# A change to a kernel

A Trainium2 kernel in Tile. Each change is traced through the code before it is run; then its result is given, and at the end why.

## The inputs

From the reference program:

~~~python
D_MODEL = 1024
BATCH = 1
SEQ = 512
DEPTH = 2
CHUNK = 64
Q_BLOCK = 128
ROPE_THETA = 10000.0
LN_EPS = 1e-5
RMS_EPS = 1e-6
A_HEADS = 8
A_HEAD_DIM = 64
IDX_HEADS = 4
IDX_DIM = 64
TOPK_MAX = 256
B_HEADS = 8
B_NOPE = 64
B_ROPE = 32
B_V = 64
B_Q_RANK = 384
B_KV_RANK = 256
C_HEADS = 16
C_HEAD_DIM = D_MODEL // C_HEADS
D_FF = 2816
CONV_WIDTH = 3
EVEN_IN_SIZES = (A_HEADS * A_HEAD_DIM, A_HEAD_DIM, A_HEAD_DIM, IDX_HEADS * IDX_DIM, IDX_DIM, IDX_HEADS, B_Q_RANK, B_KV_RANK, B_ROPE)
EVEN_IN_DIM = sum(EVEN_IN_SIZES)
EVEN_OUT_DIM = A_HEADS * A_HEAD_DIM + B_HEADS * B_V
N_EVEN = (DEPTH + 1) // 2
N_ODD = DEPTH // 2
DEEPNORM_ALPHA = (2 * DEPTH) ** 0.25
DEEPNORM_BETA = (8 * DEPTH) ** -0.25
kernel_name = 'hybrid_dsa_mla_stickbreak_convffn_deepnorm'
_drawn_inputs = setup_inputs
def setup_inputs(seed: int = 0) -> dict:
    key = jax.random.key(seed)
    ks = iter(jax.random.split(key, 23))
    D = D_MODEL
    def nrm(shape, scale):
        return jax.random.normal(next(ks), shape, jnp.float32) * scale
    x = nrm((BATCH, SEQ, D), 1.0)
    c = nrm((BATCH, D), 1.0)
    offsets = jax.random.randint(next(ks), (BATCH, 1), 0, 64, dtype=jnp.int32) * CHUNK
    positions = (offsets + jnp.arange(SEQ, dtype=jnp.int32)[None, :]).astype(jnp.int32)
    return {
        'x': x,
        'c': c,
        'positions': positions,
        'mod_w': nrm((DEPTH, D, 6 * D), 0.1 * D ** -0.5),
        'mod_b': nrm((DEPTH, 6 * D), 0.02),
        'ln_mix_g': 1.0 + nrm((DEPTH, D), 0.02),
        'ln_mix_b': nrm((DEPTH, D), 0.02),
        'ln_ffn_g': 1.0 + nrm((DEPTH, D), 0.02),
        'ln_ffn_b': nrm((DEPTH, D), 0.02),
        'ev_w_in': nrm((N_EVEN, D, EVEN_IN_DIM), D ** -0.5),
        'ev_idx_k_g': 1.0 + nrm((N_EVEN, IDX_DIM), 0.02),
        'ev_idx_k_b': nrm((N_EVEN, IDX_DIM), 0.02),
        'ev_q_norm_g': 1.0 + nrm((N_EVEN, B_Q_RANK), 0.02),
        'ev_kv_norm_g': 1.0 + nrm((N_EVEN, B_KV_RANK), 0.02),
        'ev_w_uq': nrm((N_EVEN, B_Q_RANK, B_HEADS * (B_NOPE + B_ROPE)), B_Q_RANK ** -0.5),
        'ev_w_ukv': nrm((N_EVEN, B_KV_RANK, B_HEADS * (B_NOPE + B_V)), B_KV_RANK ** -0.5),
        'ev_w_out': nrm((N_EVEN, EVEN_OUT_DIM, D), DEEPNORM_BETA * EVEN_OUT_DIM ** -0.5),
        'od_w_qkv': nrm((N_ODD, D, 3 * C_HEADS * C_HEAD_DIM), D ** -0.5),
        'od_w_out': nrm((N_ODD, C_HEADS * C_HEAD_DIM, D), DEEPNORM_BETA * (C_HEADS * C_HEAD_DIM) ** -0.5),
        'ffn_w_up': nrm((DEPTH, D, 2 * D_FF), D ** -0.5),
        'ffn_conv_w': nrm((DEPTH, CONV_WIDTH, D_FF), CONV_WIDTH ** -0.5),
        'ffn_conv_b': nrm((DEPTH, D_FF), 0.02),
        'ffn_w_down': nrm((DEPTH, D_FF, D), DEEPNORM_BETA * D_FF ** -0.5),
    }
def setup_inputs(seed=0):
    import zlib
    import numpy as np
    out = dict(_drawn_inputs(seed))
    spreads = {}
    factors = {'mod_b': 2.793,
     'ev_idx_k_g': 8.0,
     'ev_idx_k_b': 8.0,
     'ev_q_norm_g': 8.0,
     'ev_kv_norm_g': 8.0,
     'ffn_conv_b': 8.0}
    for name, (base, spread) in spreads.items():
        noise = np.random.default_rng([zlib.crc32(name.encode()), seed]).standard_normal(out[name].shape)
        drawn = base * np.exp(spread * noise) if base else spread * noise
        out[name] = __import__('jax').numpy.asarray(drawn.astype(out[name].dtype))
    for name, factor in factors.items():
        out[name] = (out[name] * factor).astype(out[name].dtype)
    return out
~~~

## The kernel

This version passes the check below. Parts that the changes do not touch are left out, as marked.

~~~python
import heapq
import math
from contextlib import ExitStack
import numpy as np
import concourse.bass as bass
import concourse.tile as tile
from concourse import mybir
from concourse._compat import with_exitstack
from concourse.masks import make_identity
F32 = mybir.dt.float32
F32R = mybir.dt.float32r
BF16 = mybir.dt.bfloat16
I32 = mybir.dt.int32
AF = mybir.ActivationFunctionType
ALU = mybir.AluOpType
PSUM = bass.MemoryType.PSUM
P = 128
D = 1024
S = 512
NT = S // P
KD = D // P
FF = 2816
NF = FF // P
AH, IH, BH, CH = 8, 4, 8, 16
ROUNDS = min(256, S // 4) // 8
ALPHA = 4.0 ** 0.25
LN_EPS = 1e-5
RMS_EPS = 1e-6
BIG = 1.0e30
NEG = -1.0e38
MARK = -3.0e38
B_SCALE = 96.0 ** -0.5
TWO_PI_PARTS = []
# ... lines 34 to 39 left out
MAGIC = 1.5 * 2.0 ** 23
PI_IN = 3.1415925
ENGINES = ("tensor", "vector", "scalar", "gpsimd", "sync")
WRITES = ("out", "accum_out")
DMA_RATE = 360.0
DMA_START = 1200.0
DMA_DONE = 980.0
DMA_AHEAD = 3000.0
PE_WINDOW = 4096.0 / 1.2
HOP = {
# ... lines 50 to 56 left out
TABLES = {
# ... lines 58 to 60 left out
PORT_WAITS = {"two ports": ("read", "write"), "two inputs": ("read",), "read": ("two ports", "two inputs"), "write": ("two ports",)}
# ... lines 62 to 64 left out
class Plan:
    def __init__(self, nc):
        self.nc = nc
        self.ops = []
        self.tiles = {}
        self.order = []
        self.table = None
        self.table_ops = []
        self.table_before = []
        self.bias = 0.0
        self.tol = 600.0
        for e in ENGINES:
            setattr(self, e, _Engine(self, e))
        self.either = _Either(self, -200.0)
        self.lazy = _Either(self, -1020.0)
    def tile(self, pool, shape, dt, tag, name, bufs):
        ap = pool.tile(shape, dt, tag=tag, name=name, bufs=bufs)
        free = 1
        for s in shape[1:]:
            free *= s
        nbytes = free * mybir.dt.size(dt)
        self.tiles[ap.tensor.name] = {"tag": tag, "bufs": bufs, "bytes": nbytes, "ops": 0, "log": [],
                                      "psum": pool is self.psum, "first": None}
        return ap
    def region(self, ap, t):
        size = mybir.dt.size(ap.dtype)
        dims = list(ap.ap)
        row = t["bytes"]
# ... lines 93 to 123 left out
        op.tiles = set()
        acc = []
# ... lines 126 to 141 left out
        for name, t, r, full, write in acc:
# ... lines 143 to 145 left out
        for name, t, r, full, write in acc:
# ... lines 147 to 172 left out
    def price(self, op):
        a, kw, fn = op.args, op.kw, op.fn
        op.nbytes = 0
        op.work = 0.0
# ... lines 177 to 182 left out
        srcs = [x for x in list(a[1:]) + list(kw.values()) if isinstance(x, bass.AP)]
        size = lambda x: math.prod(c for _, c in list(x.ap)[1:])
        psum = lambda x: self.tiles.get(x.tensor.name, {}).get("psum", False)
        if fn == "dma_start":
            op.nbytes = n * list(out.ap)[0][1] * mybir.dt.size(out.dtype)
            return 60.0 if op.eng == "sync" else 100.0
        if op.eng == "tensor":
            if fn == "transpose":
                op.work = 107.0
                return 109.0
            lhs, rhs = kw["lhsT"], kw["rhs"]
            op.work = size(rhs) * (1.6667 if lhs.dtype == F32 else 0.4167)
            if lhs.dtype == BF16:
                return max(op.work + 2.5, 56.0)
            if lhs.dtype == F32:
                return max(op.work + 2.5, size(lhs) * 1.6667)
            return max(op.work + (13.0 if size(lhs) > 64 else 7.0), size(lhs) * 0.859)
        if op.eng == "scalar":
            c = 0.833 * n + (50.0 if psum(srcs[0]) else 92.0)
            small = sum(1 for x in srcs[1:] if size(x) == 1)
            return c + 93.0 * small + (93.0 if kw.get("accum_out") is not None else 0.0)
        if op.eng == "vector":
            small = 61.0 * sum(1 for x in srcs[1:] if size(x) == 1) if fn in ("tensor_scalar", "scalar_tensor_tensor") and n > 1 else 0.0
            if fn in ("max", "match_replace", "bn_stats", "tensor_reduce", "bn_aggr"):
                n = max(size(srcs[-1] if fn != "tensor_reduce" else srcs[0]), n)
# ... lines 208 to 274 left out
        def wake(g):
            if head[g] < len(fifo[g]) and free[g]:
                for j in waiting.pop(fifo[g][head[g]], []):
                    offer(j)
# ... lines 279 to 282 left out
        def port_free(i, e):
            k = self.port(ops[i], e)
            return max((held.get(j, 0.0) for j in PORT_WAITS.get(k, ())), default=0.0)
# ... lines 286 to 288 left out
        def fill(e):
            while pend[e] and (pend[e][0][0] <= clock[e] or issued[pend[e][0][1]]):
                _, i = heapq.heappop(pend[e])
                if not issued[i]:
                    heapq.heappush(avail[e], (ops[i].prio, i))
            while avail[e] and issued[avail[e][0][1]]:
                heapq.heappop(avail[e])
        def worth(i, e):
            op = ops[i]
            if not op.alts:
                return True
            now = clock[e]
            mine = now + op.alts[e][3] + margin(op, e)
            for f, alt in op.alts.items():
                if f != e:
                    ahead = sum(cost_on(j, f) for p, j in avail[f] if p < op.prio and not issued[j])
                    if max(now, clock[f]) + ahead + alt[3] + margin(op, f) < mine:
                        return False
            return True
        def margin(op, e):
            return (op.gain if e == "gpsimd" else 0.0) + (960.0 if e == "vector" and op.first == "scalar" else 0.0)
        def cost_on(j, f):
            return ops[j].alts[f][3] if ops[j].alts else ops[j].cost
        window, busy, warm = [0], [0.0], [False]
        def pe_time(op):
            w = int(op.start // PE_WINDOW)
            while window[0] < w:
                if warm[0]:
                    warm[0] = busy[0] > 0.41 * PE_WINDOW
                else:
                    warm[0] = busy[0] > 0.76 * PE_WINDOW
                window[0] += 1
                busy[0] = 0.0
            t = op.cost if warm[0] else max(op.cost, 2.0 * op.work)
            busy[0] += op.work if warm[0] else 2.0 * op.work
            return t
# ... lines 325 to 398 left out
    def emit(self):
        for i in self.schedule():
            op = self.ops[i]
            getattr(getattr(self.nc, op.eng), op.fn)(*op.args, **op.kw)
class _Either:
    def __init__(self, plan, gain):
        self.plan, self.gain = plan, gain
    def add(self, *alts):
        op = self.plan.record(*alts[0])
        op.alts = {}
        for eng, fn, args, kw in alts:
            op.eng, op.fn, op.args, op.kw = eng, fn, args, kw
            op.alts[eng] = (fn, args, kw, self.plan.price(op))
        op.eng, op.fn, op.args, op.kw = alts[0]
        op.first, op.gain = op.eng, self.gain
        return op
    def scale(self, out, src, by):
        ts = ("tensor_scalar", (out, src, by, 0.0, ALU.mult, ALU.add), {})
        return self.add(("gpsimd", *ts), ("vector", *ts), ("scalar", "mul", (out, src, by), {}))
    def norm(self, x, mean, scale, bias):
        return self.add(
            ("scalar", "activation", (x, x, AF.Identity), {"bias": bias, "scale": scale}),
            ("vector", "tensor_scalar", (x, x, mean, scale, ALU.subtract, ALU.mult), {}))
    def square(self, out, src):
        tt = ("tensor_tensor", (out, src, src, ALU.mult), {})
        return self.add(("scalar", "activation", (out, src, AF.Square), {}), ("vector", *tt), ("gpsimd", *tt))
    def copy(self, out, src):
        return self.add(("scalar", "copy", (out, src), {}), ("vector", "tensor_copy", (out, src), {}))
    def __getattr__(self, fn):
        def call(*args, **kw):
            return self.add(("vector", fn, args, kw), ("gpsimd", fn, args, kw))
        return call
class Parts:
    def __init__(self, aps, width):
        self.aps, self.width = aps, width
    def __getitem__(self, key):
        rows, part, cols = key
        n, lo = divmod(cols.start, self.width)
        return self.aps[part][n][rows, lo:lo + cols.stop - cols.start]
class _Engine:
    def __init__(self, plan, eng):
        self.plan, self.eng = plan, eng
    def __getattr__(self, fn):
        def call(*args, **kw):
            return self.plan.record(self.eng, fn, args, kw)
        return call
@with_exitstack
def tile_trunk(ctx: ExitStack, tc: tile.TileContext, t: dict):
    nc = Plan(tc.nc)
    sb = ctx.enter_context(tc.tile_pool(name="sb", bufs=1))
    ps = ctx.enter_context(tc.tile_pool(name="ps", bufs=1, space=PSUM))
    nc.psum = ps
    count = [0]
    BUFS = {
# ... lines 453 to 455 left out
    def tl(tag, shape, dt=F32):
        count[0] += 1
        return nc.tile(sb, shape, dt, tag, f"{tag}_{count[0]}", BUFS[tag])
    def const(name, shape, dt=F32):
        return nc.tile(sb, shape, dt, name, name, 1)
    small_n = [0]
    def small(shape, dt=F32, tag="sm", bufs=8):
        count[0] += 1
        return nc.tile(sb, shape, dt, tag, f"{tag}_{count[0]}", bufs)
    BANKS = {"mm": 2, "sc": 3, "tr": 2, "md": 1}
    def bank(tag):
        count[0] += 1
        return nc.tile(ps, [P, S], F32, tag, f"{tag}_{count[0]}", BANKS[tag])
    def mm():
        return bank("mm")
    def hl():
        return tl("hl", [P, S], F32R)[:], tl("hl", [P, S], F32R)[:]
    def f32(ap):
        return ap.bitcast(F32)
    def mm3(out, terms, start=True, stop=True):
        n = len(terms)
        for i, (lh, ll, rh, rl) in enumerate(terms):
            nc.tensor.matmul(out, lhsT=lh, rhs=rh, start=start and i == 0, stop=False)
            nc.tensor.matmul(out, lhsT=lh, rhs=rl, start=False, stop=False)
            nc.tensor.matmul(out, lhsT=ll, rhs=rh, start=False, stop=stop and i == n - 1)
    def sub(eng, out, a, b):
        eng.tensor_tensor(out, a, b, ALU.subtract)
    def split(out_hi, out_lo, src, eng=nc.either):
        eng.copy(out_hi, src)
        sub(eng, out_lo, src, f32(out_hi))
    def split_ps(out_hi, out_lo, src):
        nc.scalar.copy(out_hi, src)
        sub(nc.vector, out_lo, src, f32(out_hi))
    def split_heads(tiles, src):
        for hh, x in enumerate(tiles):
            nc.scalar.copy(x[0:64, 0, :], src[64 * hh:64 * hh + 64, :])
        for hh, x in enumerate(tiles):
            nc.tensor.matmul(src[:], lhsT=minus(slice(0, 64), 1 - hh), rhs=x[0:64, 0, :], start=False, stop=True, skip_group_check=True)
        for hh, x in enumerate(tiles):
            nc.scalar.copy(x[0:64, 1, :], src[64 * hh:64 * hh + 64, :])
    def load_w(src, cols, eng=nc.lazy, tag="whl"):
        if tag == "whl":
            w = [tl(tag, [P, 2, S], F32R) for _ in range((cols + S - 1) // S)]
            w = Parts([[x[:, part, :] for x in w] for part in range(2)], S)
        else:
            n = 2 if tag == "hl" else 1
            shape = [P, S] if tag == "hl" else [P, D]
            w = Parts([[tl(tag, shape, F32R)[:] for _ in range(n)] for _ in range(2)], shape[1])
        for lo in range(0, cols, S):
            hi = min(lo + S, cols)
            raw = tl("raw", [P, S])
            nc.sync.dma_start(raw[:, :hi - lo], src(lo, hi))
            split(w[:, 0, lo:hi], w[:, 1, lo:hi], raw[:, :hi - lo], eng)
        return w
    def cols_of(src):
        return lambda lo, hi: src[:, lo:hi]
    ident = const("ident", [P, P])
    make_identity(tc.nc, ident)
    identb = const("identb", [P, P], BF16)
    nc.vector.tensor_copy(identb[:], ident[:])
    ones = const("ones", [P, P])
    nc.vector.memset(ones[:], 1.0)
    scr = tl("t2", [P, S])
    nc.gpsimd.memset(scr[:, 0:P], -1.0)
    nc.gpsimd.memset(scr[:, P:2 * P], -1.0)
    nc.gpsimd.affine_select(scr[:, P:2 * P], scr[:, P:2 * P], [[-1, P]], ALU.is_ge, 0.0, base=0, channel_multiplier=1)
    negs = const("negs", [P, 15, 64], F32R)
    nc.scalar.copy(negs[:, 0:4, :].rearrange("p a b -> p (a b)"), scr[:, 0:2 * P])
    negones = negs[:, 0:2, :].rearrange("p a b -> p (a b)")
    negtri = negs[:, 2:4, :].rearrange("p a b -> p (a b)")
    nc.gpsimd.memset(scr[:, 2 * P:3 * P], 0.0)
    nc.vector.tensor_scalar(scr[:, 3 * P:4 * P], ident[:], -1.0, None, ALU.mult)
    nc.scalar.copy(negs[:, 12:15, :].rearrange("p a b -> p (a b)"), scr[:, 5 * 64:8 * 64])
    minus = lambda rows, lo: negs[rows, 12 + lo:14 + lo, :].rearrange("p a b -> p (a b)")
    nhalf = const("nhalf", [P, 8])
    nc.vector.memset(nhalf[:], -0.5)
    halfpi = const("halfpi", [P, 1])
    nc.vector.memset(halfpi[:], math.pi / 2)
    cT = const("cT", [P, KD])
    nc.sync.dma_start(cT[:], t["cT"])
    ca = const("ca", [P, KD])
    nc.scalar.activation(ca[:], cT[:], AF.Silu)
    mbT = const("mbT", [P, 12, KD])
    lnT = const("lnT", [P, 8, KD])
    sm_in = const("sm_in", [P, 16])
    A_col = [const(f"A{i}", [P, KD]) for i in range(4)]
    B_col = [const(f"B{i}", [P, KD]) for i in range(4)]
    nc.scalar.dma_start(sm_in[:], t["sm_in"])
    nc.bias = 500.0
    posi = tl("mraw", [P, S], I32)
    nc.sync.dma_start(posi[:], t["pos"].broadcast_to((P, S)))
    posf = tl("mraw", [P, S])
    nc.vector.tensor_copy(posf[:], posi[:])
    tabs = []
    for i in range(2):
# ... lines 551 to 555 left out
        for part in TWO_PI_PARTS:
# ... lines 557 to 560 left out
        nc.scalar.activation(n[:], r[:], AF.Abs)
        nc.scalar.activation(tab[:, 0, :], n[:], AF.Sin, bias=halfpi[:], scale=-1.0)
        tabs.append(tab)
    nc.bias = 0.0
    h = tl("h", [P, KD, 2, S], F32R)
    first = [bank(g) for g in ["sc", "sc", "tr", "tr", "mm", "sc", "mm"]]
    cs = bank("md")
    MV_SPLIT = 6
    for k in range(KD):
        m0 = [tl("y", [P, 4, 256]) for _ in range(2)]
        for i in range(2):
            nc.sync.dma_start(m0[i][:], t["m0"][k, :, 4 * i:4 * i + 4, :])
        xa = tl("xres", [P, 2, S])
        xk = xa[:, 0, :]
        nc.sync.dma_start(xk, t["xT"][:, k, :])
        if k == 0:
            nc.scalar.dma_start(mbT[:], t["mbT"])
        w = load_w(cols_of(t["wina"][k]), 896)
        nc.bias = -150.0
        acc = xa[:, 1, :].rearrange("p (a b) -> p a b", a=2)
        row = lambda r: m0[r // 4][:, r % 4, :]
        for r in range(MV_SPLIT, 8):
            nc.scalar.mul(row(r), row(r), ca[:, r:r + 1])
            if r > MV_SPLIT:
                nc.gpsimd.tensor_tensor(acc[:, 1, :], row(r), acc[:, 1, :] if r > MV_SPLIT + 1 else row(MV_SPLIT), ALU.add)
        nc.vector.scalar_tensor_tensor(acc[:, 0, :], row(0), ca[:, 0:1], acc[:, 1, :], ALU.mult, ALU.add)
        for r in range(1, MV_SPLIT):
            nc.vector.scalar_tensor_tensor(acc[:, 0, :], row(r), ca[:, r:r + 1], acc[:, 0, :], ALU.mult, ALU.add)
        for i in range(2):
            nc.tensor.matmul(cs[:, 2 * k + i:2 * k + i + 1], lhsT=acc[:, 0, i * P:(i + 1) * P], rhs=ones[:, 0:1], start=True, stop=True)
        nc.vector.scalar_tensor_tensor(A_col[0][:, k:k + 1], cs[:, 2 * k + 1:2 * k + 2], 1.0, mbT[:, 1, k:k + 1], ALU.add, ALU.add)
        nc.vector.tensor_tensor(B_col[0][:, k:k + 1], cs[:, 2 * k:2 * k + 1], mbT[:, 0, k:k + 1], ALU.add)
        hk = tl("t2", [P, S])
        nc.vector.tensor_scalar(hk[:], xk, A_col[0][:, k:k + 1], B_col[0][:, k:k + 1], ALU.mult, ALU.add)
        split(h[:, k, 0, :], h[:, k, 1, :], hk[:])
        nc.bias = 0.0
        for n in range(7):
            c = slice(n * P, (n + 1) * P)
            mm3(first[n][:], [(w[:, 0, c], w[:, 1, c], h[:, k, 0, :], h[:, k, 1, :])], start=k == 0, stop=k == KD - 1)
    nc.sync.dma_start(lnT[:], t["lnT"])
    def rope(x1, x2, parts, evac=True):
        a, b, c, d = [tl("t2", [P, S]) for _ in range(4)]
        top = parts[-1][1]
        if evac:
            nc.either.copy(b[:], x1[:])
            nc.either.copy(c[:], x2[:])
        for lo, hi, tb in parts:
            rr = slice(lo, hi)
            cos, sin = tb[rr, 0, :], tb[rr, 1, :]
            if evac:
                nc.either.tensor_tensor(a[rr, :], b[rr, :], cos, ALU.mult)
                nc.either.tensor_tensor(d[rr, :], c[rr, :], sin, ALU.mult)
                nc.either.tensor_tensor(c[rr, :], c[rr, :], cos, ALU.mult)
                nc.either.tensor_tensor(b[rr, :], b[rr, :], sin, ALU.mult)
            else:
                nc.either.tensor_tensor(a[rr, :], x1[rr, :], cos, ALU.mult)
                nc.either.tensor_tensor(b[rr, :], x2[rr, :], sin, ALU.mult)
                nc.either.tensor_tensor(c[rr, :], x2[rr, :], cos, ALU.mult)
                nc.either.tensor_tensor(d[rr, :], x1[rr, :], sin, ALU.mult)
        if evac:
            b, d = d, b
        nc.either.tensor_tensor(a[:top, :], a[:top, :], b[:top, :], ALU.subtract)
        nc.either.tensor_tensor(c[:top, :], c[:top, :], d[:top, :], ALU.add)
        return a, c
    def stack_heads(r1, r2, out, scale=1.0):
        for pr in range(2):
            nat = tl("t2", [P, S])
# ... lines 628 to 640 left out
    iq = [hl(), hl()]
    stack_heads(r1, r2, iq)
    k12 = [tl("t2", [P, S]) for _ in range(2)]
    nc.scalar.copy(k12[0][:], first[2][:])
    nc.scalar.copy(k12[1][:], first[3][:])
    rk1, rk2 = rope(first[2], first[3], [(0, 64, tabs[0]), (64, P, tabs[1])])
    va = negs[:, 4:12, :].rearrange("p (a b) c -> p a b c", a=2)
    iwt = const("iwt", [P, NT, IH])
    ikn = tl("t2", [P, NT, 2, 32])
    mv = small([P, NT, 2], tag="mv4", bufs=1)
    kts = []
    for tp in range(2):
        kt = bank("sc")
        kts.append(kt)
        for j in range(2):
# ... lines 656 to 666 left out
    for tt in range(NT):
# ... lines 668 to 678 left out
    def dup_key(a, b):
        nat = tl("t2", [P, S])
        for i in range(2):
            nc.sync.dma_start(nat[64 * i:64 * i + 32, :], a)
            nc.sync.dma_start(nat[64 * i + 32:64 * i + 64, :], b)
        o = tl("qk", [P, 2, S], F32R)
        split(o[:, 0, :], o[:, 1, :], nat[:])
        return o
    ik = dup_key(ri1[0:32, :], ri2[0:32, :])
    def stacked_qk(outs, st, qs, key, n):
        for hh in range(2):
            nc.tensor.matmul(outs[hh], lhsT=st[hh][:, qs], rhs=key[:, 0, :n], start=True, stop=False)
        for hh in range(2):
            hr = slice(64 * hh, 64 * hh + 64)
            nc.tensor.matmul(outs[hh], lhsT=st[hh][hr, qs], rhs=key[hr, 1, :n], start=False, stop=True)
# ... lines 694 to 697 left out
    def evac_lat(i, o):
        nc.scalar.copy(lat[i], o[:])
    evac_lat(0, first[6])
    stack_heads(r1, r2, qa[0:2], 0.125)
    big_a = tl("row", [P, D])
    big_b = tl("row", [P, D])
    slots = {
        1: (big_a[:, 768:1024], big_b[:, 576:704]),
        2: (big_b[:, 0:384], big_b[:, 384:576]),
        3: (big_a[:, 0:512], big_a[:, 512:768]),
    }
    TOPK_BIAS, MOD_BIAS = 1500.0, 1560.0
    masks = []
    for b in range(1, NT):
        n = (b + 1) * P
        qs = slice(b * P, (b + 1) * P)
        score, mask = slots[b]
        mask = mask.bitcast(BF16)
        for pr in range(IH // 2):
            outs = [bank("sc" if pr == 0 else "tr") for _ in range(2)]
            stacked_qk([o[:, :n] for o in outs], iq[pr], qs, ik, n)
            for hh in range(2):
# ... lines 720 to 727 left out
        nc.bias = TOPK_BIAS
# ... lines 729 to 734 left out
        nc.bias = 0.0
        masks.append(mask)
    mask0 = nc.tile(sb, [P, P], BF16, "mask", "mask0", 1)
# ... lines 738 to 746 left out
    def proj(src, tag="mm"):
        w = load_w(cols_of(src), D)
        o = bank(tag)
        mm3(o[:], [(w[:, 0, k * P:(k + 1) * P], w[:, 1, k * P:(k + 1) * P], h[:, k, 0, :], h[:, k, 1, :]) for k in range(KD)])
        return o
    LATE_BANKS = ["mm", "mm", "md", "mm", "mm", "mm"]
    def lat_proj(i):
        o = proj(t["winb"][i - 1], LATE_BANKS[i - 1])
        evac_lat(i, o)
    def rms(idx, n_feat, scale=1.0):
        m = len(idx)
        sq = []
        col = bank("md")
        room = tl("y", [P, 2, S])
        room = [room[:, 0, :], room[:, 1, :], lat32[2][:, 1, :]]
        for j, i in enumerate(idx):
# ... lines 763 to 765 left out
            sq.append(q)
        for tt in range(NT):
            for j in range(m):
                nc.tensor.matmul(col[:, tt:tt + 1], lhsT=sq[j][:, tt * P:(tt + 1) * P], rhs=ones[:, 0:1], start=j == 0, stop=j == m - 1)
        rs = small([P, NT], tag="rs4", bufs=2)
        nc.vector.tensor_scalar(rs[:], col[:, :NT], 1.0 / n_feat, RMS_EPS, ALU.mult, ALU.add)
        nc.gpsimd.tensor_tensor(rs[:], rs[:], nhalf[:, :NT], ALU.pow)
        bc = bank("md")
        rbs = room[0]
        for tt in range(NT):
            rb = rbs[:, tt * P:(tt + 1) * P]
            nc.vector.tensor_scalar(rb, ones[:], rs[:, tt:tt + 1], scale, ALU.mult, ALU.mult)
            nc.tensor.matmul(bc[:, tt * P:(tt + 1) * P], lhsT=rb, rhs=ident[:], start=True, stop=True)
        out = tl("mraw", [P, S])
        nc.scalar.copy(out[:], bc[:])
        return out
    def late_queries():
        q2 = [proj(t["winb"][i], LATE_BANKS[i]) for i in (4, 5)]
        x = tl("y", [P, 2, S])
        for i in range(2):
            nc.either.copy(x[:, i, :], q2[i][:])
        return [x[:, i, :] for i in range(2)]
    nc.tol = 600.0
    for what in [3, 4, "k", 1, 2, "q", "p"]:
        if what in (1, 2, 3, 4):
# ... lines 791 to 801 left out
    nc.bias = 2300.0
    r1, r2 = rope(q2[0], q2[1], full64, False)
    stack_heads(r1, r2, qa[2:4], 0.125)
    nc.bias = 0.0
    mod_bank = ["md"]
    def mod_acc(l, part, half, init):
        shared = l == 0 and part in (2, 4)
        acc = tl("acc", [P, S])
        cols = slice(part * D + half * S, part * D + (half + 1) * S)
        if init:
            nc.gpsimd.memset(acc[:], 0.0)
            nc.sync.dma_start(acc[0:1, :], t["mod_b"][l:l + 1, cols])
        for r in range(KD):
            m = tl("mraw", [P, S])
            nc.sync.dma_start(m[:], t["mod_w"][l, r * P:(r + 1) * P, cols])
            if shared:
                if r == 0 and not init:
                    nc.lazy.scale(acc[:], m[:], ca[:, 0:1])
                else:
                    nc.lazy.scale(m[:], m[:], ca[:, r:r + 1])
                    nc.lazy.tensor_tensor(acc[:], acc[:], m[:], ALU.add)
            elif r == 0 and not init:
                nc.vector.tensor_scalar(acc[:], m[:], ca[:, 0:1], None, ALU.mult)
            else:
                nc.vector.scalar_tensor_tensor(acc[:], m[:], ca[:, r:r + 1], acc[:], ALU.mult, ALU.add)
        return acc
    def mod_cols(dst):
        l, sub_i = dst // 2, dst % 2
        lng, lnb = lnT[:, 2 * dst - 2, :], lnT[:, 2 * dst - 1, :]
        got = {}
        for what in (1, 0):
            part = 3 * sub_i + what
            c = small([P, KD], tag="mc", bufs=4)
            for half in range(2):
                acc = mod_acc(l, part, half, False)
                yield
                o = bank(mod_bank[0])
                for j in range(4):
                    nc.tensor.matmul(o[:, j:j + 1], lhsT=acc[:, j * P:(j + 1) * P], rhs=ones[:, 0:1], start=j == 0, stop=j == 3, skip_group_check=True)
                ks = slice(4 * half, 4 * half + 4)
                nc.vector.tensor_tensor(c[:, ks], o[:, :4], mbT[:, 6 * l + part, ks], ALU.add)
                yield
            got[what] = c
        sc, sh = got[1], got[0]
        nc.vector.tensor_scalar(sc[:], sc[:], 1.0, None, ALU.add)
        nc.vector.tensor_tensor(A_col[dst][:], sc[:], lng, ALU.mult)
        nc.vector.tensor_tensor(sc[:], sc[:], lnb, ALU.mult)
        nc.vector.tensor_tensor(B_col[dst][:], sc[:], sh[:], ALU.add)
    gates = {}
    def mod_gate(i):
        l, sub_i = i // 2, i % 2
        g = tl("gate", [P, D])
        gates[i] = g
        for half in range(2):
            acc = mod_acc(l, 3 * sub_i + 2, half, True)
            yield
            o = bank(mod_bank[0])
            nc.tensor.matmul(o[:], lhsT=ones[:], rhs=acc[:], start=True, stop=True)
            nc.scalar.activation(g[:, half * S:(half + 1) * S], o[:], AF.Identity, bias=ones[:, 0:1])
            yield
    def drain(gens):
        for g in gens:
            for _ in g:
                pass
    def chain(*gens):
        for g in gens:
            yield from g
    nc.tol = 0.0
    nc.bias = MOD_BIAS
    drain([mod_gate(0), mod_cols(1)])
    nc.bias = 0.0
    yT = [None] * 8
    y_tags = ["y"] * 8
    def ytile(k):
        if yT[k] is None:
            x = tl(y_tags[k], [P, 2, S], F32R)
            yT[k] = x[:, 0, :], x[:, 1, :]
        return yT[k]
    w = load_w(cols_of(t["wv"]), D)
    vb = []
    for tt in range(NT):
# ... lines 883 to 923 left out
    def values_pair(o, b, pts, parts):
        qs = slice(b * P, (b + 1) * P)
        for hh in (1, 0):
            out = o[:, qs] if hh else o[0:64, qs]
            mm3(out, [(vh, vl, pts[hh][0][:, j * P:(j + 1) * P], pts[hh][1][:, j * P:(j + 1) * P]) for j, (vh, vl) in enumerate(parts(hh)) if j <= b])
    for pr in range(4):
# ... lines 930 to 946 left out
        for b in range(NT):
# ... lines 948 to 950 left out
            for (q, kk), s_ps in zip(qk, sps):
                for pi, (qp, kp) in enumerate(((0, 0), (0, 1), (1, 0))):
                    nc.tensor.matmul(s_ps[:, :n], lhsT=q[0:96, qp, qs], rhs=kk[0:96, kp, :n], start=pi == 0, stop=False)
                nc.tensor.matmul(s_ps[:, n - P:n], lhsT=identb[:], rhs=mask0[:], start=False, stop=True)
            pts = {hh: softmax_transpose(sps[hh], n, b, None, hh) for hh in (0, 1)}
            values_pair(o, b, pts, lambda hh: [tuple(v[:, i, 128 * pr:128 * pr + (128 if hh else 64)] for i in range(2)) for v in vb])
        y = ytile(AH // 2 + pr)
        split_ps(y[0], y[1], o[:])
    va_parts = {
        0: [tuple(va[:, i, j, :] for i in range(2)) for j in range(NT)],
        1: [tuple(negs[:, 3 + 4 * i + j:5 + 4 * i + j, :].rearrange("p a b -> p (a b)") for i in range(2)) for j in range(NT)],
    }
    for pr in range(AH // 2):
        o = mm()
        for b in range(NT):
            n = (b + 1) * P
            qs = slice(b * P, (b + 1) * P)
            sps = [bank("sc"), bank("sc")]
            stacked_qk([x[:, :n] for x in sps], qa[pr], qs, ka, n)
            pts = {hh: softmax_transpose(sps[hh], n, b, masks[b], hh) for hh in (0, 1)}
# ... lines 971 to 973 left out
    def ln_rows(i):
        rows = []
        for what in range(2):
            r = tl("row", [P, D])
            nc.sync.dma_start(r[:], t["ln"][2 * i + what:2 * i + what + 1, :].broadcast_to((P, D)))
            if i < 3:
                nc.lazy.tensor_scalar(r[:], r[:], ALPHA, 0.0, ALU.mult, ALU.add)
            rows.append(r)
        return rows
    def token_sums(tt, now, before, T):
        (b12, b22), (b11, b21) = now, before
        ts_ = slice((tt - 2) * P, (tt - 1) * P)
        sub(nc.either, b11[:], b12[:], b11[:])
        split(T[1][0][:, :, ts_], T[1][1][:, :, ts_], b11[:])
        sub(nc.either, b12[:], b22[:], b12[:])
        split(T[3][0][:, :, ts_], T[3][1][:, :, ts_], b12[:])
        sub(nc.either, b11[:], b22[:], b11[:])
        split(T[2][0][:, :, ts_], T[2][1][:, :, ts_], b11[:])
        sub(nc.either, b21[:], b11[:], b21[:])
        split(T[4][0][:, :, ts_], T[4][1][:, :, ts_], b21[:])
    HF_TAGS = {(0, 0): "mraw", (0, 1): "mraw", (1, 0): "acc"}
    def ln_tile(i, tt, pss, x_in, rows, hn, xres, tags, hfs):
# ... lines 996 to 998 left out
        for half in range(2):
# ... lines 1000 to 1005 left out
        rs = small([P, 2], tag="rs", bufs=4)
# ... lines 1007 to 1010 left out
        for half in range(2):
# ... lines 1012 to 1022 left out
        for half in range(2):
# ... lines 1024 to 1027 left out
            for j in range(4):
# ... lines 1029 to 1032 left out
                else:
                    nc.scalar.activation(hf[:, j, :], tr[:, j * P:(j + 1) * P], AF.Identity, bias=b_, scale=a)
            ks = slice(4 * half, 4 * half + 4)
            split(hn[:, ks, 0, ts_], hn[:, ks, 1, ts_], hf[:])
            hfs.setdefault(tt, []).append(hf)
        if i % 2 == 0 and tt >= 2:
            if tt == 2:
                hfs["T"] = {k: [tl("y", [P, 4, 2 * P], F32R) for _ in range(2)] for k in (1, 3, 2, 4)}
            nc.bias = 670.0
            token_sums(tt, hfs[tt], hfs[tt - 2], hfs["T"])
            nc.bias = 0.0
        xn = tl("xres", [P, D])
        for half in range(2):
            c = slice(half * S, (half + 1) * S)
            nc.lazy.tensor_tensor(xn[:, c], r[half][:], rows[0][:, c], ALU.mult)
            nc.lazy.tensor_tensor(xn[:, c], xn[:, c], rows[1][:, c], ALU.add)
        xres[tt] = xn
    KEPT = [["hl", "hl", "V", "V", "qk", "qk", "whl"], ["V", "V", "qk", "qk", "whl", "whl", "whl"], ["hl", "hl", "qk", "qk", "whl"], ["V", "V", "qk", "qk", "whl", "whl", "whl"]]
    HALVES = [[(0, 1)], [(0, 1)], [(0, 1)], [(0,), (1,)]]
    def out_proj(i, src, acts, x_in, rows):
        nk = len(acts)
        hn = tl("h", [P, KD, 2, S], F32R) if i < 3 else None
# ... lines 1055 to 1058 left out
        def step(k, w, tt, halves=(0, 1)):
            ts_ = slice(tt * P, (tt + 1) * P)
            for half in halves:
                c = slice(half * S, (half + 1) * S)
                mm3(banks[tt, half][:], [(acts[k][0][:, ts_], acts[k][1][:, ts_], w[:, 0, c], w[:, 1, c])], start=k == 0, stop=k == nk - 1)
# ... lines 1064 to 1082 left out
        for tt in range(NT):
# ... lines 1084 to 1088 left out
    PLAIN = ((0, 2, 4, 6, 7, 10, 12, 14, 16, 19, 20), (2, 3, 6, 9, 14, 20, 21))
    W_TAGS = [None, "whl", "whl", "hl", "whl", "whl", "whl", "row"]
    def ffn_up(l, h, filler):
# ... lines 1092 to 1095 left out
        convT = nc.tile(sb, [P, NF, 4], F32, "conv", f"conv{l}", 1)
        nc.sync.dma_start(convT[:], t["convT"][:, l])
        Q = 2 * P
        def product(out, w, hs, start=True):
            for k in range(4):
                rh, rl = hs(k)
                wh, wl = w[0](k), w[1](k)
                for j, (x, y) in enumerate(((wh, rh), (wh, rl), (wl, rh))):
                    nc.tensor.matmul(out, lhsT=x, rhs=y, start=start and k == 0 and j == 0, stop=k == 3 and j == 2, skip_group_check=True)
        quarter = lambda kk, n: lambda k: (h[:, 4 * kk + k, 0, n * Q:(n + 1) * Q], h[:, 4 * kk + k, 1, n * Q:(n + 1) * Q])
        tsum = lambda n: lambda k: (T[n][0][:, k, :], T[n][1][:, k, :])
        def parts(slot, src):
            tag = W_TAGS[slot]
            if tag == "hl":
                w = hl()
            else:
                w = tl(tag, [P, 2, S], F32R)
                w = w[:, 0, :], w[:, 1, :]
            split(w[0], w[1], src)
            return [lambda k, x=x: x[:, k * P:(k + 1) * P] for x in w]
# ... lines 1116 to 1158 left out
        for f in range(NF):
# ... lines 1160 to 1188 left out
                nc.either.tensor_tensor(u[:, Q:2 * Q], x[:, Q:2 * Q], g[1], ALU.mult)
            us.append(u)
            if l or f % 2 == 0:
                next(filler, None)
        drain([filler])
        return us
    nc.either.gain, nc.lazy.gain = (390.0, -180.0)
    nc.tol = 300.0
    rows = ln_rows(0)
    x_in = []
    for tt in range(NT):
        x = tl("xres", [P, D])
        nc.sync.dma_start(x[:], t["x"][0, tt * P:(tt + 1) * P, :])
        for half in range(2):
            nc.lazy.tensor_scalar(x[:, half * S:(half + 1) * S], x[:, half * S:(half + 1) * S], ALPHA, 0.0, ALU.mult, ALU.add)
        x_in.append(x)
    h, xres = out_proj(0, t["w_out0"], yT, x_in, rows)
    us = ffn_up(0, h, chain(mod_gate(1), mod_cols(2)))
    rows = ln_rows(1)
    (h, _), xres = out_proj(1, t["wdown"][0], us, xres, rows)
    nc.either.gain, nc.lazy.gain = (500.0, 500.0)
# ... lines 1210 to 1215 left out
        cols = slice(2 * D + half * S, 2 * D + (half + 1) * S)
# ... lines 1217 to 1224 left out
        for tt in range(NT):
# ... lines 1226 to 1229 left out
    def stick_operands(pr):
        kp_ = proj(t["wqk"][8 + pr], "sc")
        qp = proj(t["wqk"][pr], "sc")
        KS = tl("qk", [P, 2, S], F32R)
# ... lines 1234 to 1237 left out
        QD = tl("qk", [P, 2, S], F32R)
        for lo in (0, 64):
            nc.scalar.mul(QD[lo:lo + 64, 0, :], qp[0:64, :], 0.125)
            nc.scalar.mul(QD[lo:lo + 64, 1, :], qp[64:P, :], 0.125)
        QL = tl("row", [P, 2, S], F32R)
        for hh in range(2):
            for lo, c0 in ((64 * hh, 0), (64 - 64 * hh, 2 * P)):
                rr = slice(lo, lo + 64)
                nc.vector.scalar_tensor_tensor(QL[rr, hh, c0:], qp[64 * hh:64 * hh + 64, c0:], 0.125, f32(QD[rr, hh, c0:]), ALU.mult, ALU.subtract)
        return KS, QD, QL
    scr = tl("t2", [P, S])
    nc.gpsimd.memset(scr[:, 0:P], -BIG)
    nc.gpsimd.affine_select(scr[:, 0:P], scr[:, 0:P], [[-1, P]], ALU.is_ge, 0.0, base=0, channel_multiplier=1)
    strict = nc.tile(sb, [P, P], BF16, "mask", "strict", 1)
    nc.vector.tensor_copy(strict[:], scr[:, 0:P])
    C, B1, B0, A1, A0 = range(5)
    GROUPS = [[(0, 2, 0), (1, 2, 256)], [(1, 1, 0), (1, 3, 384)], [(0, 1, 0), (0, 3, 384)], [(1, 0, 0)], [(0, 0, 0)]]
    Z_TAGS = ["md", "tr", "tr", "mm", "sc"]
    def stick_scores(KS, QD, QL):
        z = []
        for tag, grp in zip(Z_TAGS, GROUPS):
            b = bank(tag)
            z.append(b)
        for hh, _, c0 in GROUPS[C]:
# ... lines 1262 to 1276 left out
    AHEAD = 2
    def stick_softplus(z):
        xs, sp = [], []
        def finish(g):
            x = xs[g]
            nc.vector.scalar_tensor_tensor(x[:], z[g][:], 0.0, x[:], ALU.max, ALU.add)
            s = tl("hl", [P, S], F32R)
            lo = tl("t2", [P, S], F32R)
            split(s[:], lo[:], x[:])
            sp.append((s, lo))
# ... lines 1287 to 1297 left out
    def stick_weights(z, sp):
        CUMS = {
# ... lines 1300 to 1317 left out
    def stick_out(pr, av, vt):
        o = bank("mm")
        for hh in (1, 0):
            c0 = (pr % 4) * P
            vc = slice(c0, c0 + (P if hh else 64))
            out = o if hh else o[0:64, :]
            b, a = (B0, A0) if hh == 0 else (B1, A1)
            srcs = [(0, av[a], 0), (1, av[b], 0), (2, av[C], 256 * hh), (3, av[b], 384)]
            for j, x, c0 in srcs:
                n = S - j * P
                mm3(out[:, j * P:], [(vt[j][:, 0, vc], vt[j][:, 1, vc], x[0][:, c0:c0 + n], x[1][:, c0:c0 + n])], start=j == 0, stop=j == 3)
        y = ytile(pr)
        split_ps(y[0], y[1], o[:])
# ... lines 1331 to 1340 left out
        for _ in range(2):
            next(steps, None)
        av = stick_weights(z, sp)
        stick_out(pr, av, vt)
        if pr == 3:
            vt = vt_next
    nc.either.gain, nc.lazy.gain = (840.0, 410.0)
    nc.tol = 300.0
    drain([steps])
    rows = ln_rows(2)
    h, xres = out_proj(2, t["w_out1"], yT, xres, rows)
    us = ffn_up(1, h, mod_gate(3))
    rows = ln_rows(3)
    out_proj(3, t["wdown"][1], us, xres, rows)
    with tc.manual_schedule():
        nc.emit()
def lay_out(x, c, positions, mod_w, mod_b, ln_mix_g, ln_mix_b, ln_ffn_g, ln_ffn_b,
# ... lines 1358 to 1379 left out
    sm[:, 0] = np.tile(inv64, 4)
    sm[:, 1] = np.tile(inv32, 8)
# ... lines 1382 to 1386 left out
    sm[:, 6] = np.tile(np.repeat(np.float32([-1.0, 1.0]), 16), 4)
# ... lines 1388 to 1391 left out
    qa, ka, va, iq, ik, iw, cq, ckv, kr = [w[:, ofs[i]:ofs[i + 1]] for i in range(9)]
    z = lambda n: np.zeros((D, n), np.float32)
    half = lambda m, n, i: m.reshape(D, n, 2, 32)[:, :, i].reshape(D, n * 32)
# ... lines 1395 to 1399 left out
    tiles = lambda m, kd: cont(m.reshape(kd, P, m.shape[1] // P, P).transpose(2, 1, 0, 3).reshape(m.shape[1] // P, P, kd * P))
# ... lines 1401 to 1417 left out
def kernel(**inputs):
# ... lines 1419 to 1422 left out
    for name, a in lay_out(**inputs).items():
        arrays[f"in_{name}_dram"] = a
        aps[name] = nc.dram_tensor(f"in_{name}_dram", a.shape, mybir.dt.from_np(a.dtype), kind="ExternalInput").ap()
    aps["out"] = nc.dram_tensor("out_0_dram", (1, S, D), F32, kind="ExternalOutput").ap()
# ... lines 1427 to 1431 left out
~~~

## The check

Each version is built for the chip and then run in the instruction-level simulator with its race detector on. The run must end, and the outputs must be finite and agree with the reference within bounds. A version can fail by a data race, a semaphore race, a deadlock, NaN or inf, wrong values, a read of memory that it has not written, or a refusal by the build. The simulator fills memory that was never written with NaN and refuses most reads of bytes that still belong to an earlier tile. Tile gives a tile its slot at its first write; tiles of one tag take their slots in the order in which the code first writes them, while other ready work may be reordered; a deadlock over slots is found when the kernel is built.

## Change 1, to the kernel above

~~~diff
--- before.py
+++ after.py
@@ -15,6 +15,7 @@
 ALU = mybir.AluOpType
 PSUM = bass.MemoryType.PSUM
 P = 128
+COLS = 32
 D = 1024
 S = 512
 NT = S // P
@@ -75,8 +76,8 @@
         self.tol = 600.0
         for e in ENGINES:
             setattr(self, e, _Engine(self, e))
-        self.either = _Either(self, -200.0)
-        self.lazy = _Either(self, -1020.0)
+        self.either = _Either(self, 9000.0)
+        self.lazy = _Either(self, 9000.0)
     def tile(self, pool, shape, dt, tag, name, bufs):
         ap = pool.tile(shape, dt, tag=tag, name=name, bufs=bufs)
         free = 1
@@ -192,6 +193,9 @@
                 return 109.0
             lhs, rhs = kw["lhsT"], kw["rhs"]
             op.work = size(rhs) * (1.6667 if lhs.dtype == F32 else 0.4167)
+            if size(lhs) == COLS:
+                op.work /= P // COLS
+                return op.work + 2.5
             if lhs.dtype == BF16:
                 return max(op.work + 2.5, 56.0)
             if lhs.dtype == F32:
@@ -513,28 +517,25 @@
     make_identity(tc.nc, ident)
     identb = const("identb", [P, P], BF16)
     nc.vector.tensor_copy(identb[:], ident[:])
-    ones = const("ones", [P, P])
+    ones = const("ones", [P, 1])
     nc.vector.memset(ones[:], 1.0)
+    negs = const("negs", [P, 12, 64], F32R)
     scr = tl("t2", [P, S])
-    nc.gpsimd.memset(scr[:, 0:P], -1.0)
-    nc.gpsimd.memset(scr[:, P:2 * P], -1.0)
-    nc.gpsimd.affine_select(scr[:, P:2 * P], scr[:, P:2 * P], [[-1, P]], ALU.is_ge, 0.0, base=0, channel_multiplier=1)
-    negs = const("negs", [P, 15, 64], F32R)
-    nc.scalar.copy(negs[:, 0:4, :].rearrange("p a b -> p (a b)"), scr[:, 0:2 * P])
-    negones = negs[:, 0:2, :].rearrange("p a b -> p (a b)")
-    negtri = negs[:, 2:4, :].rearrange("p a b -> p (a b)")
-    nc.gpsimd.memset(scr[:, 2 * P:3 * P], 0.0)
-    nc.vector.tensor_scalar(scr[:, 3 * P:4 * P], ident[:], -1.0, None, ALU.mult)
-    nc.scalar.copy(negs[:, 12:15, :].rearrange("p a b -> p (a b)"), scr[:, 5 * 64:8 * 64])
-    minus = lambda rows, lo: negs[rows, 12 + lo:14 + lo, :].rearrange("p a b -> p (a b)")
+    nc.gpsimd.memset(scr[:, 0:2 * P], 0.0)
+    nc.vector.tensor_scalar(scr[:, 2 * P:3 * P], ident[:], -1.0, None, ALU.mult)
+    nc.scalar.copy(negs[:, 9:12, :].rearrange("p a b -> p (a b)"), scr[:, P + 64:3 * P])
+    nc.scalar.copy(negs[:, 0, :], scr[:, 0:64])
+    minus = lambda rows, lo: negs[rows, 9 + lo:11 + lo, :].rearrange("p a b -> p (a b)")
     nhalf = const("nhalf", [P, 8])
     nc.vector.memset(nhalf[:], -0.5)
     halfpi = const("halfpi", [P, 1])
     nc.vector.memset(halfpi[:], math.pi / 2)
     cT = const("cT", [P, KD])
     nc.sync.dma_start(cT[:], t["cT"])
-    ca = const("ca", [P, KD])
-    nc.scalar.activation(ca[:], cT[:], AF.Silu)
+    cab = const("cab", [P, KD, COLS])
+    nc.vector.memset(cab[:], 0.0)
+    nc.scalar.activation(cab[:, :, 0], cT[:], AF.Silu)
+    ca = cab[:, :, 0]
     mbT = const("mbT", [P, 12, KD])
     lnT = const("lnT", [P, 8, KD])
     sm_in = const("sm_in", [P, 16])
@@ -565,7 +566,6 @@
     h = tl("h", [P, KD, 2, S], F32R)
     first = [bank(g) for g in ["sc", "sc", "tr", "tr", "mm", "sc", "mm"]]
     cs = bank("md")
-    MV_SPLIT = 6
     for k in range(KD):
         m0 = [tl("y", [P, 4, 256]) for _ in range(2)]
         for i in range(2):
@@ -577,19 +577,16 @@
             nc.scalar.dma_start(mbT[:], t["mbT"])
         w = load_w(cols_of(t["wina"][k]), 896)
         nc.bias = -150.0
-        acc = xa[:, 1, :].rearrange("p (a b) -> p a b", a=2)
-        row = lambda r: m0[r // 4][:, r % 4, :]
-        for r in range(MV_SPLIT, 8):
-            nc.scalar.mul(row(r), row(r), ca[:, r:r + 1])
-            if r > MV_SPLIT:
-                nc.gpsimd.tensor_tensor(acc[:, 1, :], row(r), acc[:, 1, :] if r > MV_SPLIT + 1 else row(MV_SPLIT), ALU.add)
-        nc.vector.scalar_tensor_tensor(acc[:, 0, :], row(0), ca[:, 0:1], acc[:, 1, :], ALU.mult, ALU.add)
-        for r in range(1, MV_SPLIT):
-            nc.vector.scalar_tensor_tensor(acc[:, 0, :], row(r), ca[:, r:r + 1], acc[:, 0, :], ALU.mult, ALU.add)
+        for r in range(KD):
+            g = r % 4
+            nc.tensor.matmul(cs[COLS * g:COLS * g + COLS, 0:256], lhsT=cab[:, r, :], rhs=m0[r // 4][:, g, :], start=r < 4, stop=r >= 4, skip_group_check=True)
+        rk = xa[:, 1, 0:256]
+        nc.scalar.copy(rk, cs[:, 0:256])
+        col = 256 + 2 * k
         for i in range(2):
-            nc.tensor.matmul(cs[:, 2 * k + i:2 * k + i + 1], lhsT=acc[:, 0, i * P:(i + 1) * P], rhs=ones[:, 0:1], start=True, stop=True)
-        nc.vector.scalar_tensor_tensor(A_col[0][:, k:k + 1], cs[:, 2 * k + 1:2 * k + 2], 1.0, mbT[:, 1, k:k + 1], ALU.add, ALU.add)
-        nc.vector.tensor_tensor(B_col[0][:, k:k + 1], cs[:, 2 * k:2 * k + 1], mbT[:, 0, k:k + 1], ALU.add)
+            nc.tensor.matmul(cs[:, col + i:col + i + 1], lhsT=rk[:, i * P:(i + 1) * P], rhs=ones[:, 0:1], start=True, stop=True, skip_group_check=True)
+        nc.vector.scalar_tensor_tensor(A_col[0][:, k:k + 1], cs[:, col + 1:col + 2], 1.0, mbT[:, 1, k:k + 1], ALU.add, ALU.add)
+        nc.vector.tensor_tensor(B_col[0][:, k:k + 1], cs[:, col:col + 1], mbT[:, 0, k:k + 1], ALU.add)
         hk = tl("t2", [P, S])
         nc.vector.tensor_scalar(hk[:], xk, A_col[0][:, k:k + 1], B_col[0][:, k:k + 1], ALU.mult, ALU.add)
         split(h[:, k, 0, :], h[:, k, 1, :], hk[:])
@@ -644,7 +641,7 @@
     nc.scalar.copy(k12[0][:], first[2][:])
     nc.scalar.copy(k12[1][:], first[3][:])
     rk1, rk2 = rope(first[2], first[3], [(0, 64, tabs[0]), (64, P, tabs[1])])
-    va = negs[:, 4:12, :].rearrange("p (a b) c -> p a b c", a=2)
+    va = negs[:, 1:9, :].rearrange("p (a b) c -> p a b c", a=2)
     iwt = const("iwt", [P, NT, IH])
     ikn = tl("t2", [P, NT, 2, 32])
     mv = small([P, NT, 2], tag="mv4", bufs=1)
@@ -706,7 +703,7 @@
         2: (big_b[:, 0:384], big_b[:, 384:576]),
         3: (big_a[:, 0:512], big_a[:, 512:768]),
     }
-    TOPK_BIAS, MOD_BIAS = 1500.0, 1560.0
+    TOPK_BIAS, MOD_BIAS = 1500.0, 200.0
     masks = []
     for b in range(1, NT):
         n = (b + 1) * P
@@ -774,7 +771,7 @@
         rbs = room[0]
         for tt in range(NT):
             rb = rbs[:, tt * P:(tt + 1) * P]
-            nc.vector.tensor_scalar(rb, ones[:], rs[:, tt:tt + 1], scale, ALU.mult, ALU.mult)
+            nc.vector.tensor_scalar(rb, ones[:].broadcast_to((P, P)), rs[:, tt:tt + 1], scale, ALU.mult, ALU.mult)
             nc.tensor.matmul(bc[:, tt * P:(tt + 1) * P], lhsT=rb, rhs=ident[:], start=True, stop=True)
         out = tl("mraw", [P, S])
         nc.scalar.copy(out[:], bc[:])
@@ -856,9 +853,54 @@
             acc = mod_acc(l, 3 * sub_i + 2, half, True)
             yield
             o = bank(mod_bank[0])
-            nc.tensor.matmul(o[:], lhsT=ones[:], rhs=acc[:], start=True, stop=True)
+            nc.tensor.matmul(o[:], lhsT=ones[:].broadcast_to((P, P)), rhs=acc[:], start=True, stop=True)
             nc.scalar.activation(g[:, half * S:(half + 1) * S], o[:], AF.Identity, bias=ones[:, 0:1])
             yield
+    def strips(o, l, part, at):
+        for r in range(KD):
+            for half in range(2):
+                m = tl("mraw", [P, S])
+                nc.sync.dma_start(m[:], t["mod_w"][l, r * P:(r + 1) * P, part * D + half * S:part * D + (half + 1) * S])
+                for i in range(2):
+                    g = 2 * half + i
+                    nc.tensor.matmul(o[COLS * g:COLS * g + COLS, at:at + 256], lhsT=cab[:, r, :], rhs=m[:, 256 * i:256 * i + 256], start=r == 0, stop=r == KD - 1, skip_group_check=True)
+    def first_cols():
+        lng, lnb = lnT[:, 0, :], lnT[:, 1, :]
+        o = bank("md")
+        for what in range(2):
+            strips(o, 0, 3 + what, 256 * what)
+        x = tl("acc", [P, S])
+        nc.scalar.copy(x[:], o[:])
+        o = bank("md")
+        for j in range(4):
+            nc.tensor.transpose(o[:, j * P:(j + 1) * P], x[:, j * P:(j + 1) * P], ident[:])
+        cols = o[:].rearrange("p (w a g r) -> p w g a r", w=2, a=2, r=COLS)[:, :, :, :, 0]
+        got = []
+        for what in range(2):
+            c = small([P, KD], tag="mc", bufs=4)
+            nc.vector.tensor_tensor(c[:].rearrange("p (g a) -> p g a", a=2), cols[:, what], mbT[:, 3 + what, :].rearrange("p (g a) -> p g a", a=2), ALU.add)
+            got.append(c)
+        sh, sc = got
+        nc.vector.tensor_scalar(sc[:], sc[:], 1.0, None, ALU.add)
+        nc.vector.tensor_tensor(A_col[1][:], sc[:], lng, ALU.mult)
+        nc.vector.tensor_tensor(sc[:], sc[:], lnb, ALU.mult)
+        nc.vector.tensor_tensor(B_col[1][:], sc[:], sh[:], ALU.add)
+    def first_gate():
+        o = bank("md")
+        strips(o, 0, 2, 0)
+        x = tl("acc", [P, S])
+        nc.gpsimd.memset(x[:, 0:256], 0.0)
+        for g in range(4):
+            nc.sync.dma_start(x[COLS * g:COLS * g + 1, 0:256], t["mod_b"][0:1, 2 * D + g * 256:2 * D + (g + 1) * 256])
+        nc.vector.tensor_tensor(x[:, 0:256], o[:, 0:256], x[:, 0:256], ALU.add)
+        gate = tl("gate", [P, D])
+        gates[0] = gate
+        for half in range(2):
+            o = bank("md")
+            for i in range(2):
+                rr = slice(COLS * (2 * half + i), COLS * (2 * half + i + 1))
+                nc.tensor.matmul(o[:, 256 * i:256 * i + 256], lhsT=ones[rr, 0:1].broadcast_to((COLS, P)), rhs=x[rr, 0:256], start=True, stop=True, skip_group_check=True)
+            nc.scalar.activation(gate[:, half * S:(half + 1) * S], o[:], AF.Identity, bias=ones[:, 0:1])
     def drain(gens):
         for g in gens:
             for _ in g:
@@ -868,7 +910,8 @@
             yield from g
     nc.tol = 0.0
     nc.bias = MOD_BIAS
-    drain([mod_gate(0), mod_cols(1)])
+    first_gate()
+    first_cols()
     nc.bias = 0.0
     yT = [None] * 8
     y_tags = ["y"] * 8
@@ -958,7 +1001,7 @@
         split_ps(y[0], y[1], o[:])
     va_parts = {
         0: [tuple(va[:, i, j, :] for i in range(2)) for j in range(NT)],
-        1: [tuple(negs[:, 3 + 4 * i + j:5 + 4 * i + j, :].rearrange("p a b -> p (a b)") for i in range(2)) for j in range(NT)],
+        1: [tuple(negs[:, 4 * i + j:2 + 4 * i + j, :].rearrange("p a b -> p (a b)") for i in range(2)) for j in range(NT)],
     }
     for pr in range(AH // 2):
         o = mm()
@@ -1038,7 +1081,7 @@
         if i % 2 == 0 and tt >= 2:
             if tt == 2:
                 hfs["T"] = {k: [tl("y", [P, 4, 2 * P], F32R) for _ in range(2)] for k in (1, 3, 2, 4)}
-            nc.bias = 670.0
+            nc.bias = 100.0
             token_sums(tt, hfs[tt], hfs[tt - 2], hfs["T"])
             nc.bias = 0.0
         xn = tl("xres", [P, D])
@@ -1192,7 +1235,7 @@
                 next(filler, None)
         drain([filler])
         return us
-    nc.either.gain, nc.lazy.gain = (390.0, -180.0)
+    nc.either.gain, nc.lazy.gain = (2000.0, -180.0)
     nc.tol = 300.0
     rows = ln_rows(0)
     x_in = []
@@ -1248,6 +1291,11 @@
     scr = tl("t2", [P, S])
     nc.gpsimd.memset(scr[:, 0:P], -BIG)
     nc.gpsimd.affine_select(scr[:, 0:P], scr[:, 0:P], [[-1, P]], ALU.is_ge, 0.0, base=0, channel_multiplier=1)
+    nc.gpsimd.memset(scr[:, P:3 * P], -1.0)
+    nc.gpsimd.affine_select(scr[:, 2 * P:3 * P], scr[:, 2 * P:3 * P], [[-1, P]], ALU.is_ge, 0.0, base=0, channel_multiplier=1)
+    nc.scalar.copy(negs[:, 1:5, :].rearrange("p a b -> p (a b)"), scr[:, P:3 * P])
+    negones = negs[:, 1:3, :].rearrange("p a b -> p (a b)")
+    negtri = negs[:, 3:5, :].rearrange("p a b -> p (a b)")
     strict = nc.tile(sb, [P, P], BF16, "mask", "strict", 1)
     nc.vector.tensor_copy(strict[:], scr[:, 0:P])
     C, B1, B0, A1, A0 = range(5)
@@ -1344,7 +1392,7 @@
         stick_out(pr, av, vt)
         if pr == 3:
             vt = vt_next
-    nc.either.gain, nc.lazy.gain = (840.0, 410.0)
+    nc.either.gain, nc.lazy.gain = (9000.0, 410.0)
     nc.tol = 300.0
     drain([steps])
     rows = ln_rows(2)
~~~

### Trace

1. Hunks in order.
- `COLS = 32`; gains, biases and `price`: scheduling numbers only.
- Constants: `ones` becomes [P,1]; `negs` shrinks to 12 slots: slot 0 zeros, 9..11 for `minus`; `cab` [P,8,32] replaces `ca`.
- First loop: the matvec moves to TensorE, `cs` quadrants, columns 0:256; column sums at `col = 256 + 2 * k`.
- `va` moves to slots 1..8; `va_parts[1]` shifts by 3.
- `rms`, `mod_gate`: `ones` broadcast along the free dim.
- New `strips`, `first_cols`, `first_gate`: tags "md" (1 bank), "mraw", "acc", "mc", "gate".
- `negones`, `negtri` are written late into slots 1..4.

The dependency tracking in `record` and `region`, and `BUFS`, are left out.

2. `negs` contents. `scr[:, 0:256]` is zeroed and `scr[:, 256:384]` gets -ident. The copy reads `scr[:, 192:384]`, 192 columns for 3 slots: slot 9 zero, slots 10 and 11 -ident. The old layout had slot 12 zero, then -ident, so `minus(rows, lo)` at `9 + lo` yields the same matrices. Slot 0 comes from `scr[:, 0:64]`, which the memset wrote. Every byte read has a writer.

3. `va_parts[1]`. For i=0, j=0 it reads slots 0:2, for i=1, j=3 slots 7:9; the second slot is 1+4i+j, which is `va[:, i, j]`. The first slot fed output partitions 0:64, which `values_pair` then overwrites with hh=0 and `start=True`. Slot 0 used to hold part of `negtri` and now holds zeros; either is finite and discarded.

4. Late `negones`. `scr[:, 128:384]` is set to -1, `affine_select` shapes 256:384, and 256 columns go to slots 1..4. Do they clobber live `va`? The write is traced after layer 0's attention, on the same tile, so it is a write after read that Tile orders. The names are bound before `stick_weights` is called. `strict` still reads `scr[:, 0:P]`, untouched.

5. First loop, k=0. `cab` is zeroed, then column 0 of each r gets silu(c). r=0..3 write `cs[32g:32g+32, 0:256]` with start, r=4..7 accumulate with rhs `m0[1][:, g, :]`, which is row r. The Trainium skill, "PSUM — Partial Sum Buffer", states that a first matmul clears the bits of the bank only on the quadrants it writes, so the four groups are independent. The inputs start at partition 0 with K=128: one row tile, four column tiles, outputs at 0/32/64/96. Rows 0, 32, 64, 96 hold partial sums and the others zero. `rk` copies all 128 partitions, all written; the matmul with `ones[:, 0:1]` adds them into columns 256 and 257. That start clears the bits of the bank, but the sums were already copied into `rk`. At k=4 the columns are 264, 265, at k=7 270, 271, below 512. Each k restarts with `start=r < 4`, after the read of `rk` and under Tile's same-bank ordering. The values equal the old `acc` sum.

6. Broadcast of `ones`. In `rms` it is a VectorE input with step 0, reading the one written column. In `mod_gate` it is a stationary fp32 operand with step 0, the same matrix as before. Whether the builder accepts a zero step on `lhsT` the Trainium skill does not say; a refusal stays possible.

7. `strips`. For part 2, r=0: half 0 feeds g=0,1 and half 1 feeds g=2,3, each with start on its own quadrant; r=7 stops. Quadrant g row 0 holds columns g*256..g*256+255 of the part. In `first_cols`, what=1 starts at column 256 and clears the bits of what=0. Is what=0 finished by then? Both groups write tile `o`, but at disjoint columns, so the order depends on the dependency tracking in `record` and `region`, left out. The loads pass through tag "mraw", first written in code order, and what=0's last matmuls are ready no later than what=1's first. The skill page on PSUM says matmuls start and complete in program order. With trace order kept, only bits are cleared and the data stays; a small risk of wrong sums remains.

8. `first_cols` layout. `x` copies all 512 columns, all written. Transpose j=2w+a puts `x[q, j*128+p]` at `o[p, j*128+q]`; q=32g selects feature g*256+a*128+p, so k=2g+a. The view "(w a g r)" is 2*2*4*32=512 and `c` is viewed "(g a)", matching. what=0 is part 3, the shift, what=1 part 4, the scale, as in `mod_cols(1)` with `3 * sub_i + what`; `lnT[:, 0]`, `lnT[:, 1]` equal `2*dst-2`, `2*dst-1`. The indices agree.

9. "md" slot. Each `o` is read out (into `x`, `c` or `gate`) before the next is first written, and no reader needs a later bank, so one slot suffices. Each "mraw" tile is freed by its two matmuls, which need the "md" bank; earlier holders of "mraw" are the same as with `mod_acc`.

10. `first_gate` bias. The memset covers `x[:, 0:256]`, four DMAs write rows 0, 32, 64, 96, and the add has one PSUM input and covers all partitions. `o[:, 0:256]` was fully written. Values are right.

11. `first_gate` broadcast matmuls. half=0: i=0 has `rr` 0:32, output `o[:, 0:256]`; i=1 has `rr` 32:64, output `o[:, 256:512]`. half=1: `rr` 64:96 and 96:128. `lhsT` and `rhs` start at partition 32·(2·half+i) with K=32, so each pair lies in different row tiles. Both write all 128 partitions of one tile of 512 fp32, a single 2 KiB bank. What separates them? The columns are disjoint, so no data dependency exists, and both are ready once the add of step 10 ends; they sit next to each other on TensorE or nearly so. The skill page on PSUM states that different row tiles cannot access one bank at the same time, that software must synchronise them, and that such writes raise the collision error from 4 columns up. The Trainium skill, "TensorE: Matmul & The Clock Gate", shows matmuls in distinct row groups starting about 4 ns apart. Tile gives two TensorE instructions queue order only, which does not cover row tiles; no semaphore or other engine's access lies between the two. `skip_group_check` concerns accumulation groups. The passing `stacked_qk` sends its rows 0:64 and 64:128 to separate banks `outs[hh]`; this pair shares one.

12. Forecast. Steps 2 to 5 and 8 to 10 close. The zero-step `lhsT` of step 6 could be refused at build and would come first, but nothing printed makes that certain. The order in step 7 is a possible fault only. The pair in step 11 is unordered in the printed code on both halves. The expected first failure is a PSUM bank conflict in `first_gate`, reported as a data race; a refusal of the same pair by the build is the next most likely form.

Verdict before the run: it fails with a data race (chance of passing: 27 in 100).

### Result

The version failed with a data race.

~~~text
PsumBankConflict: PSUM bank conflict (core 0): PE WRITE(md_274_359) and the earlier PE WRITE(md_274_359) both use PSUM bank 7, partitions 0-31, and nothing orders them: the earlier instruction is PE instruction #620 and engine PE is only synchronized with PE instructions through #608. PSUM collision: two Tensor Engine matmuls from different row tiles (stationary operands at SBUF partitions 0 and 32, tiling mode 32x128) write the same PSUM bank quadrant (partitions 0-127 and 0-127) without ordering. The PE array runs different row tiles of one tiling mode concurrently; on trn2 this is NRT error 1004 (PSUM_COLLISION) at 4 or more fp32 columns per matmul and silently wrong sums at 1-2 columns.
Prior Instruction I-4006 :  PE Matmult wait:S[DVE_49]>=269 out=[dt.float32@md_274_359_set:[[512, 128], [1, 256]]] in=[dt.float32@acc_272_357_set:[[512, 32], [1, 256]], dt.float32@ones_67_set:[[1, 32], [0, 128]]] start_tensor_calc=True stop_tensor_calc=True tile_size=(32, 128) tile_position=(0, 0) 
Current Instruction I-4010 :  PE Matmult out=[dt.float32@md_274_359_set+256:[[512, 128], [1, 256]]] in=[dt.float32@acc_272_357_set+16384:[[512, 32], [1, 256]], dt.float32@ones_67_set+32:[[1, 32], [0, 128]]] start_tensor_calc=True stop_tensor_calc=True tile_size=(32, 128) tile_position=(32, 0)  update:S[PE_49]+=3
~~~

## Trying a fix

Step 11 found this: instructions I-4006 and I-4010 are `first_gate`'s `i=0` and `i=1` matmuls, stationary at partitions 0 and 32, both writing tile `md_274_359` in bank 7. One 128-row tile must serve both; column 32g of `ident` selects row 32g. No other printed pair shares the slip.

~~~diff
--- before.py
+++ after.py
@@ -899,6 +899,6 @@
             o = bank("md")
             for i in range(2):
-                rr = slice(COLS * (2 * half + i), COLS * (2 * half + i + 1))
-                nc.tensor.matmul(o[:, 256 * i:256 * i + 256], lhsT=ones[rr, 0:1].broadcast_to((COLS, P)), rhs=x[rr, 0:256], start=True, stop=True, skip_group_check=True)
+                at = COLS * (2 * half + i)
+                nc.tensor.matmul(o[:, 256 * i:256 * i + 256], lhsT=ident[:, at:at + 1].broadcast_to((P, P)), rhs=x[:, 0:256], start=True, stop=True, skip_group_check=True)
             nc.scalar.activation(gate[:, half * S:(half + 1) * S], o[:], AF.Identity, bias=ones[:, 0:1])
     def drain(gens):
~~~

Both operands now start at partition 0 with K=128, so the two matmuls use one row tile and queue order suffices. All of `x[:, 0:256]` is written and finite; `ident` picks one row, giving the same sums without new space. The message shows a zero-step stationary operand was accepted. Remaining risks are later faults hidden so far: the group order in `first_cols` and the late write of `negs`. Both look sound, so a pass is likely. Chance of passing: 86 in 100.

The patched version passed the check.

The pass confirms that the bank conflict is gone and shows no further fault; the patched version was not run on a chip. The patch cures the fault, giving up the overlap of the two row tiles. "No other printed pair shares the slip" is false: the `half=1` pair, at partitions 64 and 96, shares it, and the same lines mend it. "One 128-row tile must serve both" is too strong: separate banks would also do.

## Why change 1 failed

The rule stands in the Trainium skill, "PSUM — Partial Sum Buffer": matmuls from different row tiles may not write one bank quadrant at once, and software has to order them. Before the change, `mod_gate(0)` filled each bank of the gate with a single matmul over all 128 partitions, so no second row tile existed.

By that page a chip would raise error 1004 at 256 columns; not run on a chip.

The trace in hindsight. Step 11 decided it, with the right pair, bank sharing and rule. One detail of step 3 is false: before the change slot 0 held part of `negones`, and it was the slot in front of `va`, then slot 3, that held part of `negtri`; the conclusion that either is finite and discarded is unaffected.

The result settles step 6 for the build: the zero-step `lhsT` was accepted, as `ones_67_set:[[1, 32], [0, 128]]` shows, and the patched version keeps such broadcasts. It also keeps `strips` and `first_cols` unchanged, so the doubt of step 7 produced no failure in the simulator.

Steps 4 and 7 rested on the left-out `record` and `region`, and step 9 on the left-out `BUFS`; step 4 credited Tile with an order that also depends on the schedule `Plan` emits.

To carry over. When a change adds matmuls whose operands start at different partitions with K below 128, check whether two of them from different row tiles write the same PSUM bank quadrant with nothing but queue order between them. Disjoint columns and TensorE queue order do not separate row tiles of one tiling mode.
